# A change to a kernel

A Trainium2 kernel in raw Bass for eight cores. Each change is traced through the code before it is run; then its result is given, and at the end why.

## The inputs

From the reference program:

~~~python
D_MODEL = 2048
BATCH = 4
SEQ = 2048
DEPTH = 1
DEC_BATCH = 128
DEC_SEQ = 4
PAST_LEN = 16384
D_MIX = D_MODEL
D_POOL = D_MIX // 2
D_SSM = D_MIX - D_POOL
POOL_WINDOWS = (2, 4, 8, 16)
N_POOL_GROUPS = len(POOL_WINDOWS)
POOL_GROUP_DIM = D_POOL // N_POOL_GROUPS
POOL_BUF = max(POOL_WINDOWS) - 1
SSM_GROUP_CH = 16
N_SSM_GROUPS = D_SSM // SSM_GROUP_CH
SSM_STATE = 64
N_MEM = 256
N_XHEADS = 4
XHEAD_DIM = D_MODEL // N_XHEADS
D_FF = 5632
CONV_W = 3
CONV_BUF = CONV_W - 1
ALPHA = (2.0 * DEPTH) ** 0.25
BETA = (8.0 * DEPTH) ** -0.25
LN_EPS = 1e-5
~~~

The reference program's inputs, by name, type and shape, before any split over the cores:

~~~text
x_prompt: float32 [4, 2048, 2048]
x_sample: float32 [128, 4, 2048]
mem_prompt: float32 [4, 256, 2048]
state_pool: float32 [1, 128, 15, 1024]
state_ssm_re: float32 [1, 128, 64, 64]
state_ssm_im: float32 [1, 128, 64, 64]
state_conv: float32 [1, 128, 2, 5632]
cache_mem_k: float32 [1, 128, 256, 4, 512]
cache_mem_v: float32 [1, 128, 256, 4, 512]
w_in: float32 [1, 2048, 2048]
w_pool: float32 [1, 4, 256, 256]
pool_scale: float32 [1, 1024]
lambda_re: float32 [1, 64, 64]
lambda_im: float32 [1, 64, 64]
log_step: float32 [1, 64]
b_re: float32 [1, 64, 64, 16]
b_im: float32 [1, 64, 64, 16]
c_re: float32 [1, 64, 16, 64]
c_im: float32 [1, 64, 16, 64]
d_skip: float32 [1, 1024]
w_glu: float32 [1, 1024, 1024]
b_glu: float32 [1, 1024]
w_out: float32 [1, 2048, 2048]
ln1_g: float32 [1, 2048]
ln1_b: float32 [1, 2048]
w_q: float32 [1, 2048, 2048]
w_k: float32 [1, 2048, 2048]
w_v: float32 [1, 2048, 2048]
w_o: float32 [1, 2048, 2048]
ln2_g: float32 [1, 2048]
ln2_b: float32 [1, 2048]
w_gate: float32 [1, 2048, 5632]
w_up: float32 [1, 2048, 5632]
conv_w: float32 [1, 3, 5632]
conv_b: float32 [1, 5632]
w_down: float32 [1, 5632, 2048]
ln3_g: float32 [1, 2048]
ln3_b: float32 [1, 2048]
~~~

## The kernel

This version passes the check below. Parts that the changes do not touch are left out, as marked.

~~~python
import numpy as np
import contextlib
import concourse.bass as bass
import concourse.mybir as mybir
from concourse.bass_utils import run_bass_kernel_spmd
F32 = mybir.dt.float32
BF16 = mybir.dt.bfloat16
AF = mybir.ActivationFunctionType
ALU = mybir.AluOpType
AX = mybir.AxisListType
NCORES = 8
D = 2048
KC = 16
DP = 1024
G = 64
NST = 64
CH = 16
DFF = 5632
FC = 44
# ... lines 20 to 36 left out
NPW = 48
# ... lines 38 to 44 left out
OFF_UUP = 100352
OFF_BT = 104640
# ... lines 47 to 49 left out
OFF_E = 139520
OFF_XOWN = 165888
OFF_XT = 172288
OFF_LNT = 192800
# ... lines 54 to 57 left out
B_BF = 6
class Signals:
# ... lines 60 to 67 left out
    def up(self, name, key, by=1):
        s = self.sem(name)
        self.count[name] += by
        self.table[name, key] = self.count[name]
        return s, by
    def dma(self, name, key):
        return self.up(name, key, 16)
    def at(self, name, key):
        return self.sem(name), (1 if self.known is None else self.known[name, key])
# ... lines 77 to 84 left out
        self.bank, self.before, self.after, self.level, self.turn = [], [], [], {}, 0
# ... lines 86 to 93 left out
def build_program(nc, sig, io):
    def din(name, shape):
        io["ins"][name] = nc.dram_tensor(name, list(shape), F32, kind="ExternalInput").ap()
        return io["ins"][name]
    def dout(name, shape):
        return nc.dram_tensor(name, list(shape), F32, kind="ExternalOutput").ap()
    def sb(name, shape, dt, off):
        nbytes = int(np.prod(shape[1:])) * (2 if dt == BF16 else 4)
        assert off % 32 == 0 and off + nbytes <= SB_END, (name, off, nbytes)
        return nc.alloc_sbuf_tensor_at(name, list(shape), dt, offset=SB_BASE + off).ap()
    xp = din("xp", [8, 128, KC, 128])
    xo = din("xo", [8, 128, KC, 128])
# ... lines 106 to 113 stand in the diff
    ssm_in.update({n: din(n, [128, 32, CH]) for n in ("bre", "bim", "cre", "cim")})
    mvals = din("mvals", [128, NPW])
    cst_bf = din("cst_bf", [128, 320])
    dskT = din("dskT", [128, G])
    h0_d = din("h0", [128, 2, 32, 16])
    w_glu = din("w_glu", [2, 128, 8, 512])
    b_glu = din("b_glu", [128, 8])
    xr = din("xr", [128, KC, NCOL])
    w_out = din("w_out", [8, 128, KC, 256])
    ones_d = din("ones_bf", [128, 128])
    ln_d = {n: din(n, [128, KC]) for n in ("ln1_g", "ln1_b", "ln2_g", "ln2_b", "ln3_g", "ln3_b")}
    memT = din("memT", [128, KC, NMEM])
    w_k = din("w_k", [8, 128, KC, 256])
    w_v = din("w_v", [8, 128, KC, 256])
    w_q = din("w_q", [8, 128, KC, 256])
    w_o = din("w_o", [8, 128, KC, 256])
    kTs = din("kTs", [16, 128, KC, NMEM])
    vs = din("vs", [16, 128, 2, D])
    w_gate = din("w_gate", [22, 128, KC, 256])
# ... lines 133 to 142 stand in the diff
    p_mem_v = dout("p_mem_v", [2, 128, D])
    p_conv = dout("p_conv", [128, FC, 2])
    s_conv = dout("s_conv", [128, FC, 16, 2])
    yT = dout("yT", [128, KC, NCOL])
    PS = [nc.alloc_psum_tensor("psb%d" % i, [128, 512], F32).ap() for i in range(6)]
    PSBF = [nc.alloc_psum_tensor("psbf%d" % i, [128, 1024], BF16).ap() for i in range(2)]
    Xre = sb("Xre", [128, 32, 8, CH], BF16, 0)
    Xim = sb("Xim", [128, 32, 8, CH], BF16, 8192)
    Yre = sb("Yre", [128, 32, 17, CH], BF16, OFF_Y)
    Yim = sb("YimN", [128, 32, 17, CH], BF16, OFF_Y + 17408)
    A = [sb("A%d" % i, [128, 32, NPW], F32, OFF_Y + 6144 * i) for i in range(4)]
    PWre = sb("PWre", [128, 32, NPW], F32, 51200)
    PWim = sb("PWim", [128, 32, NPW], F32, 57344)
    UT = sb("UT", [128, G, 2, K1], BF16, OFF_UT)
    sm, o = {}, OFF_UT
    for n in ("bre", "bim", "cre", "cim", "BBre", "BBim", "ncim"):
        sm[n] = sb("sm_" + n, [128, 32, CH], F32, o); o += 2048
# ... lines 160 to 162 left out
    UUP = sb("UUP", [128, G, 8, CH], BF16, OFF_UUP)
    UUO = sb("UUO", [128, G, 8, CH], BF16, OFF_UUO)
    XPRE = [sb("XPRE%d" % i, [128, KC, 128], BF16, OFF_UUO + 4096 * i) for i in range(4)]
    WIS = [sb("WIS%d" % i, [128, KC, 512], BF16, OFF_WIS + 16384 * i) for i in range(2)]
    XOWN = sb("XOWN", [128, 8, KC, 128], BF16, OFF_XOWN)
    o = OFF_MISC
    XSH = sb("XSH", [128, KC, 96], BF16, o)
# ... lines 170 to 199 stand in the diff
    H0 = sb("H0", [128, 2, 32, 16], F32, o); o += 4096
# ... lines 201 to 206 stand in the diff
    o += 4096
    TMP = [sb("TMP%d" % par, [128, 2, 128], F32, o + 1024 * par) for par in range(2)]
    Z2 = sb("Z2", [MR, 8, 16, 8, CH], BF16, 161792)
# ... lines 210 to 213 left out
    BT = sb("BTt", [128, KC, NCOL], BF16, OFF_BT)
# ... lines 215 to 219 left out
    MT = sb("MT", [128, KC, NMEM], BF16, OFF_BT)
    STG = [sb("STG%d" % i, [128, 256], F32, OFF_BT + 8192 + 2048 * i) for i in range(2)]
# ... lines 222 to 227 left out
    GS = sb("GS", [128, 16, 6], F32, o); o += 384
    AS = sb("AS", [128, 16, 4], F32, o); o += 256
    CW = sb("CW", [128, FC, 4], F32, o); o += 704
    FL = sb("FL", [128, 1], F32, o)
    SCV = sb("SCV", [128, FC, 16, 2], F32, OFF_LNT)
    PCV = sb("PCV", [128, FC, 2], F32, OFF_LNT + 5632)
    SL = sb("SL", [128, NCOL], BF16, OFF_LNT + 5632 + 352)
    UE = [sb("UE%d" % i, [128, NCOL], BF16, OFF_LNT + 8768 + 2208 * i) for i in range(2)]
    ACTG = [sb("ACTG%d" % i, [128, 8, NCOL], BF16, OFF_BT + 17440 * i) for i in range(2)]
# ... lines 237 to 240 left out
    t_us = [tiles.new() for _ in range(2)]
    TR_ORDER = [("p", i) for i in range(8)] + [("o", i) for i in range(8)] + [("s", i) for i in range(2)]
    t_tr = {k: tiles.new(B_BF + i % 2) for i, k in enumerate(TR_ORDER)}
    t_p = {m: (tiles.new(), tiles.new(), tiles.new(drains=2)) for m in range(8)}
# ... lines 245 to 249 left out
    for q in range(16):
        if q + 1 < 16:
            plan_a1(q + 1)
        for g2 in (2 * q, 2 * q + 1):
            t_sp[g2] = tiles.new()
# ... lines 255 to 292 left out
    def n_f(gi):
        return 8 if gi < NGRP - 1 else FC - 8 * (NGRP - 1)
# ... lines 295 to 305 left out
    before = tiles.before
# ... lines 307 to 309 left out
    def full(t):
        return sig.sem("tile_full"), t + 1
# ... lines 312 to 317 left out
        return sig.up("bank%d_drained" % tiles.bank[t], t)
    def drained(t, n=None):
        v = tiles.after[t] if n is None else before[t] + n
# ... lines 321 to 331 stand in the diff
        w_free[key] = last_in.get(slot)
        last_in[slot] = last_tile
        w_view[key] = buf[:, 0:kcw * ncols].rearrange("p (k n) -> p k n", n=ncols)
    for m in range(8):
        plan_load("ip", m, ("ip", m), KC, 128, t_p[m][2])
    j = 0
    for b in range(2):
        plan_load("main", j, ("glu", b), 8, 512, t_glu[4 * b + 3][2]); j += 1
    for b in range(8):
        plan_load("main", j, ("out", b), KC, 256, t_out[2 * b + 1][2]); j += 1
    for b in range(8):
        plan_load("main", j, ("k", b), KC, 256, t_k[2 * b + 1]); j += 1
    for b in range(8):
        plan_load("main", j, ("v", b), KC, 256, t_v[b, 1]); j += 1
    for b in range(8):
        plan_load("main", j, ("q", b), KC, 256, t_q[2 * b + 1][2]); j += 1
    for q in range(16):
        i_last = 36 + 4 * q + 3
        plan_load("main", j, ("sk", q), KC, NMEM, t_s[i_last]); j += 1
        plan_load("main", j, ("sv", q), 2, D, t_o[i_last]); j += 1
    for b in range(8):
        plan_load("main", j, ("wo", b), KC, 256, t_wo[2 * b + 1][2]); j += 1
    last_in["3a"] = last_in["3b"] = last_in[3]
    for b in range(22):
        plan_load("gu", 2 * b, ("g", b), KC, 256, t_g[2 * b + 1][2])
        plan_load("gu", 2 * b + 1, ("u", b), KC, 256, t_up[2 * b + 1][2])
    j = 0
    for gi in range(NGRP):
        for nb in range(8):
            plan_load("dn", j, ("d", gi, nb), n_f(gi), 256, t_dn[gi, 2 * nb + 1][2]); j += 1
# ... lines 362 to 366 left out
    def pe_program(pe):
# ... lines 368 to 380 left out
        for half in range(2):
            t = t_us[half]
# ... lines 383 to 387 left out
        pe.wait_ge(*drained(t_u["o", 1, 7]))
        for src, i in TR_ORDER:
            t = t_tr[src, i]
# ... lines 391 to 398 stand in the diff
            else:
                U = UUP if src == "p" else UUO
                for k in range(8):
                    ins = pe.transpose(out=bank(t)[:, k * 128:(k + 1) * 128], in_=sc_view(U[:, 8 * i + k, :, :]), identity=IDB)
            ins.then_inc(*fill(t))
        for m in range(8):
            W = w_view["ip", m]
            pe.wait_ge(*w_ready(("ip", m)))
            ta, tb, tc = t_p[m]
            for t in t_p[m]:
# ... lines 409 to 418 left out
        def stage_a1(q):
            for par in range(2):
                pe.wait_ge(*free(t_b[q, par]))
            for gi in range(2):
                g2 = 2 * q + gi
                pe.wait_ge(*sig.at("d4", g2))
                for part, Xt in ((0, Xre), (1, Xim)):
                    for par in range(2):
                        ins = pe.matmul(out=bank(t_b[q, par])[:, gi * 256:(gi + 1) * 256], lhsT=sc_view(Xt[prow[par], g2, :, :]),
                                        rhs=D4[g2 % 4][prow[par], 4 * part:4 * part + 4, :].rearrange("p a n -> p (a n)"),
# ... lines 429 to 447 left out
        for i in (("o", 6), ("o", 7), ("s", 0), ("s", 1)):
            pe.wait_ge(*drained(t_tr[i]))
# ... lines 450 to 453 left out
        pe.wait_ge(*sig.at("wpl", 0))
        for m in range(8):
            g = m // 2
            if m % 2 == 0:
                pe.wait_ge(*sig.at("pt_done", 2 * g + 1))
            for t in t_wp[m]:
                pe.wait_ge(*free(t))
            for kc in range(2):
                for t, (c0, c1) in zip(t_wp[m], BLOCKS):
                    ins = pe.matmul(bank(t)[:, 0:c1 - c0], WPL[:, g, kc, (m % 2) * 128:(m % 2) * 128 + 128],
# ... lines 464 to 466 left out
        def stage_a2(q):
            for par in range(2):
                pe.wait_ge(*free(t_t[q, par]))
            for gi in range(2):
                g2 = 2 * q + gi
                for part, (Xt, Yt) in enumerate(((Xre, Yre), (Xim, Yim))):
                    for par in range(2):
                        ins = pe.matmul(out=bank(t_t[q, par])[:, gi * 256:(gi + 1) * 256], lhsT=sc_view(Xt[prow[par], g2, :, :]),
                                        rhs=sc_view(Yt[prow[par], g2, 0:16, :]), start=(part == 0), stop=(part == 1))
                        if gi == 1 and part == 1:
                            ins.then_inc(*fill(t_t[q, par]))
        def stage_b2(q):
# ... lines 479 to 485 left out
            for gi in range(2):
                g2 = 2 * q + gi
# ... lines 488 to 655 left out
    def evacuate(eng, is_act, out, src):
        if is_act:
            return eng.activation(out=out, in_=src, func=AF.Copy)
        return eng.tensor_copy(out=out, in_=src)
    def tr_copies(eng, me):
        eng.wait_ge(*sig.at("table_step", "last_y"))
        for n, (src, i) in enumerate(TR_ORDER):
            if (n % 2 == 0) != (me == "act"):
                continue
            t = t_tr[src, i]
# ... lines 666 to 672 left out
    def act_program(act):
# ... lines 674 to 681 left out
        for src, half, s8 in U_ORDER:
# ... lines 683 to 685 left out
            act.activation(out=U[:, 32 * half:32 * half + 32, s8, :], in_=bank(t).rearrange("p (g c) -> p g c", c=CH),
                           func=AF.Copy).then_inc(*drain(t))
        for half in range(2):
            t = t_us[half]
            act.wait_ge(*full(t))
            act.activation(out=UUs4[:, 32 * half:32 * half + 32, :], in_=bank(t)[0:64, :].rearrange("p (g c) -> p g c", c=CH),
                           func=AF.Copy).then_inc(*drain(t))
        tr_copies(act, "act")
        act.wait_ge(*sig.at("e_zero", 1))
        for m in range(8):
            ta, tb, _ = t_p[m]
            e0 = E[m % 2]
# ... lines 698 to 706 stand in the diff
                act.wait_ge(*full(t))
                act.activation(out=BCT[q % 2][par].rearrange("p g t n -> p (g t n)"), in_=bank(t), func=AF.Copy).then_inc(*drain(t))
        bct_copies(0)
        for q in range(16):
            if q + 1 < 16:
                bct_copies(q + 1)
            for g2 in (2 * q, 2 * q + 1):
                t = t_sp[g2]
                act.wait_ge(*full(t))
                act.activation(out=SP[:, g2, :, :], in_=bank(t)[:, 0:2 * K1].rearrange("p (r k) -> p r k", r=2),
                               func=AF.Copy).then_inc(*drain(t))
        act.wait_ge(*sig.at("psc", 0))
        for m in range(8):
            for t, (c0, c1) in zip(t_wp[m], BLOCKS):
                act.wait_ge(*full(t))
                act.activation(out=ABT[:, m, c0:c1], in_=bank(t)[:, 0:c1 - c0], func=AF.Copy, scale=PSC[:, m:m + 1]).then_inc(*drain(t))
        def t_copies(q):
            for par in range(2):
                t = t_t[q, par]
                act.wait_ge(*drained(t, 1))
                act.activation(out=TDO[q % 2][par][:, :, 128:256], in_=bank(t).rearrange("p (g n) -> p g n", g=2)[:, :, 128:256],
                               func=AF.Copy).then_inc(*drain(t))
        t_copies(0)
        for q in range(16):
            if q + 1 < 16:
                t_copies(q + 1)
            for par in range(2):
# ... lines 734 to 736 left out
                act.activation(out=zv, in_=bank(t)[0:MR, :].rearrange("p (g j c) -> p g j c", g=2, c=CH),
                               func=AF.Gelu_apprx_tanh).then_inc(*drain(t))
        for m in range(8):
            t = t_z[m, 0]
            act.wait_ge(*full(t))
            act.activation(out=ZT[:, m, 0:512].rearrange("p (j k) -> p j k", k=64),
                           in_=bank(t)[:, 0:8 * ZR].rearrange("p (j k) -> p j k", k=ZR)[:, :, 1:65], func=AF.Copy).then_inc(*drain(t))
# ... lines 744 to 753 left out
        def layer_norm(i, grid):
# ... lines 755 to 759 left out
            if i == 2:
                act.wait_ge(*sig.at("scv", 0))
                act.wait_ge(*sig.at("pcv", 0))
            inv = 1.0 / D
            for b, (c0, c1) in enumerate(BLOCKS):
# ... lines 765 to 767 left out
                act.activation(out=p1[:, 0:n], in_=p1[:, 0:n], func=AF.Copy, scale=inv).then_inc(*drain(s1[b]))
# ... lines 769 to 773 left out
            for kc in range(KC):
                TMPS = LNT[2] if kc % 2 == 0 else LNT[0]
                act.wait_ge(*drained(s2[2], 2 + kc))
                act.activation(out=RT[:, kc, :], in_=TMPS, func=AF.Identity, scale=GB[i][:, 0, kc:kc + 1],
                               bias=GB[i][:, 1, kc:kc + 1]).then_inc(*sig.up("ln_out_a", (i, kc)))
        act.wait_ge(*full(t_out[15][2]))
        layer_norm(0, t_out)
        for mo in range(16):
            t = t_k[mo]
            act.wait_ge(*full(t))
            act.activation(out=KT[:, mo, :], in_=bank(t)[:, 0:NMEM], func=AF.Copy).then_inc(*drain(t))
        for blk in range(8):
            for mt in range(2):
                t = t_v[blk, mt]
                act.wait_ge(*full(t))
                act.activation(out=VV[:, mt, blk * 256:(blk + 1) * 256], in_=bank(t)[:, 0:256], func=AF.Copy).then_inc(*drain(t))
        act.wait_ge(*sig.at("stg0", 15))
        act.wait_ge(*sig.at("stg1", 15))
        for mo in range(16):
            for t, (c0, c1) in zip(t_q[mo], BLOCKS):
                act.wait_ge(*full(t))
                act.activation(out=QT[:, mo, c0:c1], in_=bank(t)[:, 0:c1 - c0], func=AF.Copy, scale=SCALE).then_inc(*drain(t))
        for i in range(NA + 2):
# ... lines 797 to 804 left out
            if 0 <= i - 2 < NA:
# ... lines 806 to 812 left out
                act.activation(out=dst, in_=bank(t)[:, 0:512].rearrange("p (d k) -> p d k", d=4)[:, :, 0:n],
                               func=AF.Copy).then_inc(*drain(t))
        act.wait_ge(*full(t_wo[15][2]))
        layer_norm(1, t_wo)
        act.wait_ge(*sig.at("ln_out_a", (1, KC - 1)))
# ... lines 818 to 820 left out
        for f in range(FC):
# ... lines 822 to 824 left out
            if f >= 2:
                act.wait_ge(*sig.at("conv_t", (f - 2, "w0")))
            act.activation(out=ge[:, 0:364], in_=bank(ta)[:, 0:364], func=AF.Copy).then_inc(*drain(ta))
            act.wait_ge(*full(tb))
            act.activation(out=ge[:, 364:728], in_=bank(tb)[:, 0:364], func=AF.Copy).then_inc(*drain(tb))
            act.wait_ge(*full(tc))
            act.activation(out=ge[:, 728:C_SMP], in_=bank(tc)[:, 0:C_SMP - 728], func=AF.Copy).then_inc(*drain(tc))
            act.wait_ge(*full(t_up[f][0]))
            if f >= 2:
                act.wait_ge(*sig.at("act_g", f - 2))
            act.activation(out=ue[:, 0:364], in_=bank(t_up[f][0])[:, 0:364], func=AF.Copy).then_inc(*drain(t_up[f][0]))
# ... lines 836 to 842 stand in the diff
                act.wait_ge(*sig.at("silu", (f - 1, 0)))
            act.wait_ge(*sig.at("ge_halo", f))
            act.activation(out=CA, in_=ge[:, 0:C_SMP], func=AF.Identity, scale=w2, bias=bb).then_inc(*sig.up("conv_a", f))
            act.activation(out=AS, in_=GS[:, :, 2:6], func=AF.Identity, scale=w2, bias=bb).then_inc(*sig.up("conv_as", f))
            act.wait_ge(*sig.at("conv_t", (f, "w0")))
# ... lines 848 to 850 left out
            act.wait_ge(*sig.at("conv_t", (f, "s0")))
# ... lines 852 to 855 left out
    def dve_program(dve):
# ... lines 857 to 870 left out
        bi = MV.unsqueeze(1).to_broadcast([128, 32, NPW])
        tt(A[0], bc(sm["th"], NPW), bi, ALU.mult)
        step(tt(A[1], bc(sm["a"], NPW), bi, ALU.mult), "mag")
# ... lines 874 to 899 left out
        t1 = T[0][:, 0:512].rearrange("p (g c) -> p g c", c=CH)
        t2 = T[1][:, 0:512].rearrange("p (g c) -> p g c", c=CH)
        tt(t1, bc(sm["kre"], CH), sm["bre"], ALU.mult)
        step(tt(t2, bc(sm["kim"], CH), sm["bim"], ALU.mult))
        step(tt(sm["BBre"], t1, t2, ALU.subtract))
        tt(t1, bc(sm["kre"], CH), sm["bim"], ALU.mult)
        step(tt(t2, bc(sm["kim"], CH), sm["bre"], ALU.mult))
        step(tt(sm["BBim"], t1, t2, ALU.add))
        step(ts(sm["ncim"], sm["cim"], -1.0, ALU.mult))
        def powers_times(h, ns, i0, pairs, last):
            gs = slice(8 * h, 8 * h + 8)
            v1 = T[0][:, 0:8 * ns * CH].rearrange("p (g s c) -> p g s c", s=ns, c=CH)
            v2 = T[1][:, 0:8 * ns * CH].rearrange("p (g s c) -> p g s c", s=ns, c=CH)
            pre = PWre[:, gs, i0:i0 + ns].unsqueeze(3).to_broadcast([128, 8, ns, CH])
            pim = PWim[:, gs, i0:i0 + ns].unsqueeze(3).to_broadcast([128, 8, ns, CH])
            bs = lambda v: v[:, gs, :].unsqueeze(2).to_broadcast([128, 8, ns, CH])
# ... lines 916 to 924 left out
        for m in range(8):
            _, _, tc = t_p[m]
            nst = m // 2 + 1
            e0, es0 = E[m % 2], Es[m % 2]
            dve.wait_ge(*full(tc))
# ... lines 930 to 936 stand in the diff
            dve.tensor_copy(out=PPS[:, m, :], in_=e0[:, 1:16, 65]).then_inc(*sig.up("pps", m))
# ... lines 938 to 944 stand in the diff
            rw = 1.0 / float(1 << nst)
            dve.wait_ge(*sig.at("sum_" + me, (m, nst - 1, 1)))
            if m == 0:
                dve.wait_ge(*sig.at("invc", 0))
            def sub(out, a, e):
                return dve.scalar_tensor_tensor(out=out, in0=a, scalar=rw, in1=e, op0=ALU.mult, op1=ALU.subtract)
            sub(PT[:, m, 0:896].rearrange("p (s k) -> p s k", k=64), cur[:, 0:14, 2:66], e0[:, 0:14, 2:66])
# ... lines 952 to 958 stand in the diff
                              op=ALU.subtract).then_inc(*sig.up("pt_done", m))
        for hf in range(2):
# ... lines 961 to 963 left out
            dve.wait_ge(*(sig.at("hb", (0, 8)) if hf else sig.at("pt_done", 7)))
# ... lines 965 to 1038 left out
        def layer_norm(i, grid):
# ... lines 1040 to 1061 left out
            for kc in range(KC):
                TMPS = LNT[2] if kc % 2 == 0 else LNT[0]
                if kc >= 2:
                    dve.wait_ge(*sig.at("ln_out_a", (i, kc - 2)))
# ... lines 1066 to 1110 left out
        def stt(out, in0, sc, in1):
            return dve.scalar_tensor_tensor(out=out, in0=in0, scalar=sc, in1=in1, op0=ALU.mult, op1=ALU.add)
        dve.wait_ge(*sig.at("ln_out_a", (1, KC - 1)))
        dve.wait_ge(*sig.at("cw", 0))
        def conv(gi):
            for f in range(8 * gi, 8 * gi + n_f(gi)):
                tc = t_g[f][2]
                ge, ue = GE[f % 2], UE[f % 2]
                dve.wait_ge(*full(tc))
# ... lines 1120 to 1125 stand in the diff
                for t, (c0, c1) in list(zip(t_up[f], BLOCKS))[1:]:
                    dve.wait_ge(*full(t))
                    dve.tensor_copy(out=ue[:, c0:c1], in_=bank(t)[:, 0:c1 - c0]).then_inc(*drain(t))
# ... lines 1129 to 1135 left out
                stt(ca_end, pair(ge, 832, 65)[:, :, 0:64], w1, ca_end).then_inc(*sig.up("conv_t", (f, "w1")))
                dve.wait_ge(*sig.at("conv_t", (f, "w1")))
                stt(CA[:, 128:896], ge[:, 0:768], w0, CA[:, 128:896])
                ca_two = pair(CA, 0, 64)
# ... lines 1140 to 1146 stand in the diff
                dve.wait_ge(*sig.at("silu", (f, 1)))
                dve.wait_ge(*drained(t_up[f][0]))
                dve.wait_ge(*drained(t_up[f][2]))
# ... lines 1150 to 1167 left out
    def pool_sums(eng, me, m):
        cur, curs, ci = E[m % 2], Es[m % 2], m % 2
        base = 4 if me == "pool" else 2
        for st in range(m // 2 + 1):
            d = 1 << st
            ni = base if ci != base else base + 1
            nx, nxs = E[ni], Es[ni]
            if st:
                eng.wait_ge(*sig.at("sum_" + me, (m, st - 1, 0)))
            eng.tensor_tensor(out=nx[:, d:16, :], in0=cur[:, d:16, :], in1=cur[:, 0:16 - d, :], op=ALU.add)
            eng.tensor_tensor(out=nx[:, 0:d, 1:66], in0=cur[:, 0:d, 1:66], in1=cur[:, 16 - d:16, 0:65],
# ... lines 1179 to 1183 left out
            cur, curs, ci = nx, nxs, ni
# ... lines 1185 to 1211 left out
    def pool_program(pool):
        def load(key, src):
            if w_free[key] is not None:
                pool.wait_ge(*full(w_free[key]))
            pool.dma_start(out=w_view[key], in_=src, max_dma_last_dim=8192).then_inc(*sig.dma(w_slot[key], key))
        tt = lambda out, a, b, op: pool.tensor_tensor(out=out, in0=a, in1=b, op=op)
        pool.dma_start(out=XPRE[0], in_=xp[0], max_dma_last_dim=8192).then_inc(*sig.dma("xp0", 0))
        pool.dma_start(out=WIS[0], in_=w_in_s[0], max_dma_last_dim=8192).then_inc(*sig.dma("wis0", 0))
        for s8 in range(1, 4):
            pool.dma_start(out=XPRE[s8], in_=xp[s8], max_dma_last_dim=8192).then_inc(*sig.dma("xp%d" % s8, s8))
        pool.dma_start(out=WIS[1], in_=w_in_s[1], max_dma_last_dim=8192).then_inc(*sig.dma("wis1", 0))
        pool.dma_start(out=CST, in_=cst_bf).then_inc(*sig.dma("cst", 0))
        pool.dma_start(out=ONES, in_=ones_d).then_inc(*sig.dma("ones", 0))
# ... lines 1225 to 1235 left out
        for s8 in range(4, 8):
            pool.wait_ge(*full(t_u["p", 1, s8 - 4]))
            pool.dma_start(out=XPRE[s8 % 4], in_=xp[s8], max_dma_last_dim=8192).then_inc(*sig.dma("xp%d" % (s8 % 4), s8))
        for s8 in range(8):
            pool.dma_start(out=XOWN[:, s8], in_=xo[s8], max_dma_last_dim=8192).then_inc(*sig.dma("xo%d" % s8, 0))
        pool.dma_start(out=XSH, in_=xsh, max_dma_last_dim=8192).then_inc(*sig.dma("xsh", 0))
        load(("ip", 0), w_in_p[0])
# ... lines 1243 to 1279 stand in the diff
            if g2 >= 4:
# ... lines 1281 to 1286 stand in the diff
            hstep_n[0] += 1
            ins.then_inc(*sig.up("h0_step", k))
            pool.wait_ge(*sig.at("h0_step", k))
# ... lines 1290 to 1302 left out
        hstep(tt(H0, H0, SP[:, :, :, 128:K1].rearrange("p g r k -> p r g k"), ALU.add), "out")
        pool.wait_ge(*sig.at("hb", (1, 8)))
        CP = [t.rearrange("p g k -> p (g k)")[:, 0:480].rearrange("p (g b k) -> p g b k", b=4, k=15) for t in TQ]
# ... lines 1306 to 1313 stand in the diff
        load(("glu", 1), w_glu[1])
        pool.wait_ge(*full(t_z[7, 1]))
        for b in range(8):
            load(("out", b), w_out[b])
# ... lines 1318 to 1331 left out
        pool.dma_start(out=MT, in_=memT, max_dma_last_dim=8192).then_inc(*sig.dma("mem", 0))
        for b in range(8):
            load(("k", b), w_k[b])
        for b in range(8):
            load(("v", b), w_v[b])
        for b in range(8):
            load(("q", b), w_q[b])
        for q in range(16):
            load(("sk", q), kTs[q])
            load(("sv", q), vs[q])
        for b in range(8):
            load(("wo", b), w_o[b])
        layer_norm(1, t_wo)
        pool.wait_ge(*full(t_ln[1][1][2]))
        def gate_up(gi):
            for b in range(4 * gi, 4 * gi + n_f(gi) // 2):
                if b == 0:
                    load(("g", 0), w_gate[0])
                load(("u", b), w_up[b])
                if b + 1 < 22:
                    load(("g", b + 1), w_gate[b + 1])
        def down(gi):
            for nb in range(8):
                load(("d", gi, nb), w_down[gi, nb][:, 0:n_f(gi), :])
# ... lines 1356 to 1361 left out
    def sp_program(sp):
        for n in ("lstep", "lre", "lim"):
            sp.dma_start(out=sm[n], in_=ssm_in[n]).then_inc(*sig.dma("ld_" + n, 0))
        sp.dma_start(out=MV, in_=mvals).then_inc(*sig.dma("mv", 0))
        for n in ("bre", "bim", "cre", "cim"):
            sp.dma_start(out=sm[n], in_=ssm_in[n]).then_inc(*sig.dma("ld_" + n, 0))
        sp.dma_start(out=DSK, in_=dskT).then_inc(*sig.dma("dsk", 0))
        sp.dma_start(out=PSC, in_=pscale).then_inc(*sig.dma("psc", 0))
        sp.dma_start(out=BG, in_=b_glu).then_inc(*sig.dma("bglu", 0))
        for i in range(3):
            sp.dma_start(out=GB[i][:, 0, :], in_=ln_d["ln%d_g" % (i + 1)]).then_inc(*sig.dma("gb%d" % i, 0))
# ... lines 1373 to 1390 stand in the diff
        sp.dma_start(out=H0, in_=h0_d).then_inc(*sig.dma("h0", 0))
        sp.wait_ge(*sig.at("hb", (1, 8)))
        sp.dma_start(out=p_ssm, in_=HB[:, 8, :, :]).then_inc(*sig.dma("p_ssm", 0))
        sp.wait_ge(*sig.at("h0_step", "out"))
        sp.dma_start(out=s_ssm, in_=H0).then_inc(*sig.dma("s_ssm", 0))
        sp.wait_ge(*full(t_y[15, 1]))
        for q in range(4):
            sp.dma_start(out=RT[:, 4 * q:4 * q + 4, :], in_=xr[:, 4 * q:4 * q + 4, :]).then_inc(*sig.dma("xr%d" % q, 0))
        for mo in range(16):
            sp.wait_ge(*drained(t_k[mo]))
            sp.dma_start(out=p_mem_k[mo], in_=STG[mo % 2]).then_inc(*sig.dma("stg%d" % (mo % 2), mo // 2))
        for blk in range(8):
            for mt in range(2):
                sp.wait_ge(*drained(t_v[blk, mt]))
                sp.dma_start(out=p_mem_v[mt, :, blk * 256:(blk + 1) * 256],
                             in_=STG[mt]).then_inc(*sig.dma("stg%d" % mt, 8 + blk))
# ... lines 1407 to 1416 stand in the diff
        sp.dma_start(out=s_conv, in_=SCV).then_inc(*sig.dma("scv", 0))
# ... lines 1418 to 1424 stand in the diff
        def _(e):
            pe_program(e)
        @block.scalar
# ... lines 1428 to 1438 left out
def _tile_w(w, ncols):
    K, N = w.shape
    return np.ascontiguousarray(w.reshape(K // 128, 128, N // ncols, ncols).transpose(2, 1, 0, 3))
def _fm(v, nch):
    return np.ascontiguousarray(v.reshape(nch, 128).T)
def prep_shared(inp):
    sh = {}
    w_in = inp["w_in"][0]
    sh["w_in_p"] = _tile_w(w_in[:, :DP], 128)
    sh["w_in_s"] = _tile_w(w_in[:, DP:], 512)
    sh["w_pool"] = np.ascontiguousarray(inp["w_pool"][0].reshape(4, 2, 128, 256).transpose(0, 2, 1, 3))
    sh["pscale"] = _fm(inp["pool_scale"][0], 8)
    return sh
def _tokens(x):
    return np.ascontiguousarray(x.reshape(64, 2, 8, KC, 128).transpose(2, 4, 3, 1, 0).reshape(8, 128, KC, 128))
def prep_core(inp, c):
# ... lines 1455 to 1459 left out
    xs = inp["x_sample"][16 * c:16 * c + 16]
    smp = xs.transpose(2, 1, 0).reshape(KC, 128, NSMP)
# ... lines 1462 to 1471 stand in the diff
    return d
def prep_shared_ssm(inp):
    sh = {}
    pl = lambda a: np.ascontiguousarray(a.reshape(32, 2, 64, *a.shape[2:]).transpose(1, 2, 0, *range(3, a.ndim + 1))
                                        .reshape(128, 32, *a.shape[2:]))
    lre, lim = inp["lambda_re"][0], inp["lambda_im"][0]
    sh["lre"], sh["lim"] = pl(lre), pl(lim)
    sh["lstep"] = pl(np.broadcast_to(inp["log_step"][0][:, None], (G, NST)))
# ... lines 1480 to 1482 left out
    mv = np.concatenate([-np.arange(16), np.arange(17), 16 * np.arange(2, 17)]).astype(np.float32)
    sh["mvals"] = np.ascontiguousarray(np.broadcast_to(mv[None], (128, NPW)))
    ident = np.eye(128, dtype=np.float32)
    sidx = np.arange(128) // 16
    mask = (sidx[None, :] >= sidx[:, None]).astype(np.float32)
    i64 = np.concatenate([np.eye(64, dtype=np.float32)] * 2, 0)
    sh["cst_bf"] = np.ascontiguousarray(np.concatenate([ident, mask, i64], 1))
    dsk = inp["d_skip"][0].reshape(G, CH)
    sh["dskT"] = np.ascontiguousarray(np.tile(dsk.T, (8, 1)))
    return sh
def prep_core_ssm(inp, c):
    d = {}
    pl = lambda a: a.reshape(32, 2, 64, 16).transpose(1, 2, 0, 3).reshape(128, 32, 16)
    hre = inp["state_ssm_re"][0, 16 * c:16 * c + 16].transpose(1, 2, 0)
    him = inp["state_ssm_im"][0, 16 * c:16 * c + 16].transpose(1, 2, 0)
    d["h0"] = np.ascontiguousarray(np.stack([pl(hre), pl(him)], 1))
    return d
def prep_shared_rest(inp):
# ... lines 1501 to 1506 left out
    sh["ones_bf"] = np.ones((128, 128), np.float32)
    return sh
def _cols(own, smp, halo):
    F_ = own.shape[1]
    a = own.reshape(64, 16, F_).transpose(1, 0, 2)
    b = smp.transpose(1, 0, 2).reshape(NSMP, F_)
    return np.concatenate([a[0:14].reshape(896, F_), halo[0:1], a[14], halo[1:2], a[15], b], 0).T
def prep_core_rest(inp, c):
# ... lines 1515 to 1517 left out
    halo = xp[NOWN - 2:NOWN] if half == 1 else np.zeros((2, D), np.float32)
    xs = inp["x_sample"][16 * c:16 * c + 16]
    xr = _cols(own, xs, halo)
    d = {"xr": np.ascontiguousarray(xr.reshape(KC, 128, NCOL).transpose(1, 0, 2))}
    return d
def uncols(a):
    a = a.T
    s = np.concatenate([a[0:896].reshape(14, 64, -1), a[None, 897:961], a[None, 962:1026]], 0)
    own = s.transpose(1, 0, 2).reshape(NOWN, -1)
    smp = a[C_SMP:].reshape(4, 16, -1).transpose(1, 0, 2)
# ... lines 1528 to 1533 left out
def prep_core_attn(inp, c):
# ... lines 1535 to 1537 left out
    d["memT"] = np.ascontiguousarray(mem.T.reshape(KC, 128, NMEM).transpose(1, 0, 2))
    ck = inp["cache_mem_k"][0, 16 * c:16 * c + 16].reshape(16, NMEM, D)
    d["kTs"] = np.ascontiguousarray(ck.transpose(0, 2, 1).reshape(16, KC, 128, NMEM).transpose(0, 2, 1, 3))
    cv = inp["cache_mem_v"][0, 16 * c:16 * c + 16].reshape(16, 2, 128, D)
    d["vs"] = np.ascontiguousarray(cv.transpose(0, 2, 1, 3))
    return d
def prep_shared_ffn(inp):
# ... lines 1545 to 1547 left out
    wd = inp["w_down"][0].reshape(FC, 128, 8, 256)
    wdp = np.zeros((NGRP * 8, 128, 8, 256), np.float32)
    wdp[:FC] = wd
    sh["w_down"] = np.ascontiguousarray(wdp.reshape(NGRP, 8, 128, 8, 256).transpose(0, 3, 2, 1, 4))
    cw = np.concatenate([inp["conv_w"][0], inp["conv_b"][0][None]], 0)
    sh["convw"] = np.ascontiguousarray(cw.reshape(4, FC, 128).transpose(2, 1, 0))
    return sh
# ... lines 1555 to 1561 stand in the diff
def build_once(known):
    nc = bass.Bass("TRN2", target_bir_lowering=False)
    io = {"ins": {}}
    with contextlib.ExitStack() as stack:
        sig = Signals(nc, stack, known)
# ... lines 1567 to 1574 left out
def kernel(**inputs):
# ... lines 1576 to 1581 left out
    for c in range(NCORES):
# ... lines 1583 to 1585 left out
        in_maps.append({k: np.ascontiguousarray(v, dtype=np.float32) for k, v in d.items() if k in ins})
    res = run_bass_kernel_spmd(nc, in_maps, core_ids=list(range(NCORES))).results
    B, S = 4, 2048
    y_p = np.zeros((B, S, D), np.float32)
    y_s = np.zeros((128, 4, D), np.float32)
    p_pool = np.zeros((1, B, 15, DP), np.float32)
    p_re = np.zeros((1, B, G, NST), np.float32)
    p_im = np.zeros((1, B, G, NST), np.float32)
    p_conv = np.zeros((1, B, 2, DFF), np.float32)
    p_mk = np.zeros((1, B, NMEM, NH, HD), np.float32)
    p_mv = np.zeros((1, B, NMEM, NH, HD), np.float32)
    s_pool = np.zeros((1, 128, 15, DP), np.float32)
    s_re = np.zeros((1, 128, G, NST), np.float32)
    s_im = np.zeros((1, 128, G, NST), np.float32)
    s_conv = np.zeros((1, 128, 2, DFF), np.float32)
    for c in range(NCORES):
        o = {k: np.asarray(v) for k, v in res[c].items()}
        b, half = c // 2, c % 2
        yT = o["yT"].transpose(1, 0, 2).reshape(D, NCOL)
        own, smp = uncols(yT)
# ... lines 1606 to 1612 stand in the diff
        s_conv[0, qs] = o["s_conv"].transpose(2, 3, 1, 0).reshape(16, 2, DFF)
        if half == 1:
            p_pool[0, b] = o["p_pool"].transpose(2, 1, 0).reshape(15, DP)
            ps_ = o["p_ssm"].reshape(2, 64, 2, 32)
            p_re[0, b] = ps_[:, :, 0].transpose(2, 0, 1).reshape(G, NST)
            p_im[0, b] = ps_[:, :, 1].transpose(2, 0, 1).reshape(G, NST)
            p_conv[0, b] = o["p_conv"].transpose(2, 1, 0).reshape(2, DFF)
            p_mk[0, b] = o["p_mem_kT"].reshape(D, NMEM).T.reshape(NMEM, NH, HD)
            p_mv[0, b] = o["p_mem_v"].reshape(NMEM, D).reshape(NMEM, NH, HD)
    return (y_p, y_s, p_pool, p_re, p_im, p_conv, p_mk, p_mv, s_pool, s_re, s_im, s_conv)
~~~

## The check

Each version is built for the chip and then run in the instruction-level simulator with its race detector on. The run must end, and the outputs must be finite and agree with the reference within bounds. A version can fail by a data race, a semaphore race, a deadlock, NaN or inf, wrong values, a read of memory that it has not written, or a refusal by the build. The simulator fills memory that was never written with NaN and refuses most reads of bytes that still belong to an earlier tile.

## Change 1, to the kernel above

~~~diff
--- before.py
+++ after.py
@@ -106,8 +106,8 @@
     xsh = din("xsh", [128, KC, 96])
     w_in_s = din("w_in_s", [2, 128, KC, 512])
     w_in_p = din("w_in_p", [8, 128, KC, 128])
-    poolT = din("poolT", [8, 128, 16, 15])
-    invc = din("invc", [128, 8, 16])
+    poolT = din("poolT", [128, 8, 16, 15])
+    invc = din("invc", [128, 4, 16])
     w_pool = din("w_pool", [4, 128, 2, 256])
     pscale = din("pscale", [128, 8])
     ssm_in = {n: din(n, [128, 32]) for n in ("lre", "lim", "lstep")}
@@ -133,10 +133,10 @@
     w_up = din("w_up", [22, 128, KC, 256])
     w_down = din("w_down", [NGRP, 8, 128, 8, 256])
     convw = din("convw", [128, FC, 4])
-    convT = din("convT", [FC, 128, 16, 2])
+    convT = din("convT", [128, FC, 16, 2])
     flag = din("flag", [128, 1])
     p_pool = dout("p_pool", [128, 8, 15])
-    s_pool = dout("s_pool", [8, 128, 16, 15])
+    s_pool = dout("s_pool", [128, 8, 16, 15])
     p_ssm = dout("p_ssm", [128, 2, 32])
     s_ssm = dout("s_ssm", [128, 2, 32, 16])
     p_mem_k = dout("p_mem_kT", [KC, 128, NMEM])
@@ -170,30 +170,32 @@
     HB = sb("HB", [128, 9, 2, 32], F32, o); o += 3072
     DSK = sb("DSK", [128, G], F32, o); o += 256
     COEF = sb("COEF", [128, 32, 8], F32, o); o += 1024
-    MV = sb("MV", [128, NPW], F32, o); o += 192
     PSC = sb("PSC", [128, 8], F32, o); o += 32
     UUs4 = sb("UUs4", [64, G, CH], BF16, o)
     SG = [sb("SG%d" % i, [128, 512], BF16, o + 1024 * i) for i in range(2)]
     D4 = [sb("D4%d" % i, [128, 8, 64], BF16, o + 1024 * i) for i in range(2)]
-    D4 += [sb("D4%d" % i, [128, 8, 64], BF16, 112832 + 1024 * (i - 2)) for i in range(2, 4)]
+    D4 += [sb("D4%d" % i, [128, 8, 64], BF16, OFF_UUP + 1024 * (i - 2)) for i in range(2, 4)]
     o += 2048
     BCT = [[sb("BCT%d%d" % (i, par), [128, 2, 2, 128], BF16, o + 2048 * i + 1024 * par) for par in range(2)] for i in range(2)]
-    WIP = [sb("WIP%d" % i, [128, KC, 128], BF16, (o, 104640, 108736)[i]) for i in range(3)]
+    WIP = [sb("WIP%d" % i, [128, KC, 128], BF16, (o, OFF_BT)[i]) for i in range(2)]
     o += 4096
     PPS = sb("PPS", [128, 8, 15], F32, o); o += 480
     L16 = sb("L16", [128, 4, 32], F32, o); o += 512
     L256 = sb("L256", [128, 4, 32], F32, o); o += 512
     BG = sb("BGLU", [128, 8], F32, o); o += 32
+    MV = sb("MV", [128, NPW], F32, o)
+    INVC = sb("INVC", [128, 4, 16], F32, o); o += 256
     assert o <= 211072
     CST = sb("CST", [128, 320], BF16, 211072)
     IDB, MASK, I64R = CST[:, 0:128], CST[:, 128:256], CST[:, 256:320]
+    UUsQ = sb("UUsQ", [16, 4, G, CH], BF16, OFF_E)
     UUs = sb("UUs", [16, G, 4, CH], BF16, OFF_E + 2 * 4224)
-    E = [sb("E%d" % i, [128, 16, 66], F32, OFF_E + i * 4224 if i < 4 else 112832 + (i - 4) * 4224) for i in range(6)]
-    o = OFF_E + 4 * 4224
-    Es = [sb("Es%d" % i, [128, 16, 19], F32, o + i * 1216 if i < 4 else 161792 + (i - 4) * 1216) for i in range(6)]
-    INVC = sb("INVC", [128, 8, 16], F32, o + 4 * 1216)
+    o = OFF_BT + 4096
+    PH = sb("PH", [128, 8, 16, 15], F32, o); o += 7680
+    E = [sb("E%d" % i, [128, 16, 66], F32, (OFF_E, OFF_E + 4224, OFF_E + 8448, OFF_E + 12672, o, OFF_UUP)[i]) for i in range(6)]
+    o += 4224
+    Es = [sb("Es%d" % i, [128, 16, 19], F32, OFF_E + 16896 + i * 1216 if i < 5 else o) for i in range(6)]
     PT = sb("PT", [128, 8, NCOL], BF16, OFF_BT + 8 * NCOL * 2)
-    WPL = sb("WPL", [128, 4, 2, 256], BF16, OFF_UUP)
     ABT = sb("ABT", [128, KC, NCOL], BF16, OFF_BT)
     SP = sb("SP", [128, 32, 2, K1], F32, 161792)
     o = OFF_E
@@ -201,6 +203,7 @@
     TQ = [sb("TQ%d" % i, [128, 32, 16], F32, o + 2048 * i) for i in range(3)]; o += 6144
     TS = [sb("TS%d" % i, [128, 2, 16, 8], F32, o + 1024 * i) for i in range(2)]; o += 2048
     CC = [sb("CC%d" % i, [128, 8, 4, 15], F32, o + 1920 * i) for i in range(2)]; o += 3840
+    WPL = sb("WPL", [128, 4, 2, 256], BF16, o)
     o = OFF_BT + 8 * NCOL * 2
     SBF = sb("SBF", [128, 2, 32, MR], BF16, o); o += 10368
     TDO = [[sb("TDO%d%d" % (i, par), [128, 2, 256], BF16, o + 2048 * i + 1024 * par) for par in range(2)] for i in range(2)]
@@ -321,11 +324,11 @@
         return sig.sem("bank%d_drained" % tiles.bank[t]), v
     w_slot, w_free, w_view, last_in = {}, {}, {}, {}
     def plan_load(ring, i, key, kcw, ncols, last_tile):
-        slot = {"main": i % 4, "gu": i % 3, "dn": "3" + "ab"[i % 2], "ip": "p%d" % (i % 3)}[ring]
+        slot = {"main": i % 4, "gu": i % 3, "dn": "3" + "ab"[i % 2], "ip": "p%d" % (i % 2)}[ring]
         if ring == "dn":
             buf = WS[3][:, 2048 * (i % 2):2048 * (i % 2) + 2048]
         elif ring == "ip":
-            buf = WIP[i % 3].rearrange("p k n -> p (k n)")
+            buf = WIP[i % 2].rearrange("p k n -> p (k n)")
         else:
             buf = WS[slot]
         w_slot[key] = "ws%s_loaded" % slot
@@ -391,8 +394,7 @@
             if before[t]:
                 pe.wait_ge(*free(t))
             if src == "s":
-                for q in range(4):
-                    pe.wait_ge(*sig.at("uus%d" % q, 0))
+                pe.wait_ge(*sig.at("uus_turned", 0))
                 for k in range(32):
                     ins = pe.transpose(out=bank(t)[64:128, k * 16:(k + 1) * 16], in_=sc_view(UUs[:, 32 * i + k, :, :]),
                                        identity=IDB[0:16, 0:16])
@@ -698,9 +700,15 @@
             act.wait_ge(*full(ta))
             if m >= 2:
                 act.wait_ge(*sig.at("pt_done", m - 2))
+            else:
+                act.wait_ge(*sig.at("hist", 0))
+            act.activation(out=Es[m % 2][:, :, 0:15], in_=PH[:, m], func=AF.Copy).then_inc(*sig.up("es_hist", m))
             act.activation(out=e0[:, 0:8, 2:66], in_=bank(ta).rearrange("p (s k) -> p s k", k=64), func=AF.Copy).then_inc(*drain(ta))
             act.wait_ge(*full(tb))
             act.activation(out=e0[:, 8:16, 2:66], in_=bank(tb).rearrange("p (s k) -> p s k", k=64), func=AF.Copy).then_inc(*drain(tb))
+            act.wait_ge(*drained(t_p[m][2]))
+            act.wait_ge(*sig.at("es_hist", m))
+            act.activation(out=PH[:, m], in_=Es[m % 2][:, :, 4:19], func=AF.Copy).then_inc(*sig.up("es_rolled", m))
         def bct_copies(q):
             for par in range(2):
                 t = t_b[q, par]
@@ -836,7 +844,7 @@
             act.wait_ge(*drained(tc, 1))
             act.activation(out=ge[:, 896:C_SMP:65], in_=ge[:, 896:C_SMP:65], func=AF.Copy, scale=FL[:, 0:1]).then_inc(*sig.up("ge_halo", f))
             act.activation(out=PCV[:, f, :], in_=ge[:, 960:C_SMP:65], func=AF.Copy).then_inc(*sig.up("pcv_done", f))
-            act.wait_ge(*drained(tc, 2))
+            act.wait_ge(*drained(tc))
             act.activation(out=SCV[:, f, :, :], in_=GS[:, :, 4:6], func=AF.Copy).then_inc(*sig.up("scv_done", f))
             w0, w1, w2, bb = (CW[:, f, jj:jj + 1] for jj in range(4))
             if f >= 1:
@@ -930,7 +938,7 @@
             dve.wait_ge(*sig.at("e_zero", 2))
             if m >= 2:
                 dve.wait_ge(*sig.at("pt_done", m - 2))
-                dve.wait_ge(*sig.at("spool%d" % (m % 2), m - 2))
+                dve.wait_ge(*sig.at("es_rolled", m - 2))
             dve.tensor_copy(out=e0[:, :, 0:2], in_=bank(tc)[:, 64:96].rearrange("p (s k) -> p s k", k=2)).then_inc(*drain(tc))
             dve.tensor_copy(out=es0[:, :, 15:19], in_=smp_iq(bank(tc)[:, 0:64])).then_inc(*drain(tc))
             dve.wait_ge(*drained(t_p[m][1]))
@@ -938,7 +946,7 @@
             me, base = ("pool", 4) if m in POOL_M else ("dve", 2)
             if me == "dve":
                 dve.wait_ge(*drained(tc))
-                dve.wait_ge(*sig.at("pool_hist%d" % (m % 2), m))
+                dve.wait_ge(*sig.at("es_hist", m))
                 pool_sums(dve, "dve", m)
             ci = base if nst % 2 == 1 else base + 1
             cur, curs = E[ci], Es[ci]
@@ -952,7 +960,7 @@
             sub(PT[:, m, 896:C_SMP].rearrange("p (s k) -> p s k", k=65), cur[:, 14:16, 1:66], e0[:, 14:16, 1:66])
             sub(PT[:, m, C_SMP:NCOL].rearrange("p (i q) -> p q i", q=16), curs[:, :, 15:19], es0[:, :, 15:19])
             tmpc = curs[:, :, 0]
-            dve.tensor_tensor(out=tmpc, in0=cur[:, :, 2], in1=INVC[:, m, :], op=ALU.mult).then_inc(*sig.up("first_sum", m))
+            dve.tensor_tensor(out=tmpc, in0=cur[:, :, 2], in1=INVC[:, m // 2, :], op=ALU.mult).then_inc(*sig.up("first_sum", m))
             dve.wait_ge(*sig.at("first_sum", m))
             dve.tensor_tensor(out=PT[:, m, 0:896:64], in0=tmpc[:, 0:14], in1=e0[:, 0:14, 2], op=ALU.subtract)
             dve.tensor_tensor(out=PT[:, m, 897:C_SMP:65], in0=tmpc[:, 14:16], in1=e0[:, 14:16, 2],
@@ -1120,6 +1128,9 @@
                 dve.wait_ge(*drained(tc, 1))
                 if f >= 1:
                     dve.wait_ge(*sig.at("conv_as", f - 1))
+                if f == 0:
+                    dve.wait_ge(*sig.at("conv_hist", 0))
+                dve.tensor_copy(out=GS[:, :, 0:2], in_=SCV[:, f, :, :])
                 dve.tensor_copy(out=GS[:, :, 2:6], in_=smp_iq(bank(tc)[:, 298:362])).then_inc(*drain(tc))
                 if f >= 2:
                     dve.wait_ge(*sig.at("act_g", f - 2))
@@ -1140,7 +1151,7 @@
                 stt(ca_two, pair(ge, 896, 65)[:, :, 0:64], w0, ca_two)
                 stt(ca_end, pair(ge, 768, 64), w0, ca_end).then_inc(*sig.up("conv_t", (f, "w0")))
                 dve.wait_ge(*sig.at("conv_as", f))
-                dve.wait_ge(*sig.at("conv_hist", f))
+                dve.wait_ge(*drained(tc))
                 stt(AS, GS[:, :, 1:5], w1, AS).then_inc(*sig.up("conv_t", (f, "s1")))
                 dve.wait_ge(*sig.at("conv_t", (f, "s1")))
                 stt(AS, GS[:, :, 0:4], w0, AS).then_inc(*sig.up("conv_t", (f, "s0")))
@@ -1243,37 +1254,36 @@
         pool.wait_ge(*sig.at("table_step", "last_y"))
         pool.memset(UT[:, :, 0, 128:K1], 0.0).then_inc(*sig.up("ut_zero", 0))
         pool.memset(UT[0:64, :, 1, 128:K1], 0.0).then_inc(*sig.up("ut_zero", 1))
-        pool.wait_ge(*full(t_us[1]))
-        for i in (0, 1, 4, 5):
+        for i in range(4):
+            pool.wait_ge(*sig.at("uus%d" % i, 0))
+        pool.tensor_copy(out=UUs, in_=UUsQ.rearrange("p i g c -> p g i c")).then_inc(*sig.up("uus_turned", 0))
+        pool.wait_ge(*sig.at("uus_turned", 0))
+        for i in (0, 1):
             pool.memset(Es[i], 0.0)
         for i in (0, 1):
             ins = pool.memset(E[i], 0.0)
         ins.then_inc(*sig.up("e_zero", 1))
-        pool.wait_ge(*full(t_tr["p", 7]))
+        pool.wait_ge(*full(t_tr["o", 7]))
         load(("ip", 1), w_in_p[1])
-        load(("ip", 2), w_in_p[2])
-        pool.dma_start(out=WPL, in_=w_pool.rearrange("b p k n -> p b k n")).then_inc(*sig.dma("wpl", 0))
         pool.wait_ge(*full(t_tr["s", 1]))
-        for i in (2, 3):
+        for i in (2, 3, 4, 5):
             pool.memset(Es[i], 0.0)
         for i in (2, 3, 4, 5):
             ins = pool.memset(E[i], 0.0)
         ins.then_inc(*sig.up("e_zero", 2))
         for m in range(8):
-            if 2 < m + 2 < 8:
-                load(("ip", m + 2), w_in_p[m + 2])
+            if 1 < m + 1 < 8:
+                load(("ip", m + 1), w_in_p[m + 1])
             if m in POOL_M:
                 pool.wait_ge(*sig.at("e_zero", 2))
                 pool.wait_ge(*drained(t_p[m][1]))
                 pool.wait_ge(*drained(t_p[m][2]))
-                pool.wait_ge(*sig.at("pool_hist%d" % (m % 2), m))
+                pool.wait_ge(*sig.at("es_hist", m))
                 if m > 1:
                     pool.wait_ge(*sig.at("pt_done", m - 2))
                 pool_sums(pool, "pool", m)
         pool.wait_ge(*sig.at("l_mats", 0))
         pool.wait_ge(*sig.at("cst", 0))
-        for i in range(4):
-            pool.wait_ge(*sig.at("uus%d" % i, 0))
         for g2 in range(32):
             if g2 == 2:
                 pool.wait_ge(*sig.at("pt_done", POOL_M[-1]))
@@ -1281,6 +1291,10 @@
                 pool.wait_ge(*full(t_b[(g2 - 4) // 2, 1]))
             tt(D4[g2 % 4], COEF[:, g2, :].unsqueeze(2).to_broadcast([128, 8, 64]),
                I64R.unsqueeze(1).to_broadcast([128, 8, 64]), ALU.mult).then_inc(*sig.up("d4", g2))
+            if g2 == 6:
+                pool.wait_ge(*sig.at("pt_done", 7))
+                pool.wait_ge(*sig.at("es_rolled", 7))
+                pool.dma_start(out=WPL, in_=w_pool.rearrange("b p k n -> p b k n")).then_inc(*sig.dma("wpl", 0))
         hstep_n = [0]
         def hstep(ins, key=None):
             k = key or hstep_n[0]
@@ -1306,8 +1320,6 @@
         for gr in range(4):
             states(pool, "pool", 1, CP, gr)
         pool.wait_ge(*sig.at("s_ssm", 0))
-        pool.wait_ge(*sig.at("spool0", 6))
-        pool.wait_ge(*sig.at("spool1", 7))
         pool.wait_ge(*sig.at("sbf_im", 3))
         pool.wait_ge(*sig.at("sbf_re", 3))
         load(("glu", 0), w_glu[0])
@@ -1373,18 +1385,12 @@
             sp.dma_start(out=GB[i][:, 1, :], in_=ln_d["ln%d_b" % (i + 1)]).then_inc(*sig.dma("gb%d" % i, 1))
         sp.wait_ge(*drained(t_us[1]))
         for i in range(4):
-            sp.dma_start(out=UUs[:, :, i, :], in_=UUs4[16 * i:16 * i + 16, :, :]).then_inc(*sig.dma("uus%d" % i, 0))
+            sp.dma_start(out=UUsQ[:, i, :, :], in_=UUs4[16 * i:16 * i + 16, :, :]).then_inc(*sig.dma("uus%d" % i, 0))
         sp.dma_start(out=INVC, in_=invc).then_inc(*sig.dma("invc", 0))
-        sp.wait_ge(*sig.at("e_zero", 1))
-        for m in range(8):
-            es0 = Es[m % 2]
-            if m >= 2:
-                sp.wait_ge(*sig.at("pt_done", m - 2))
-                sp.wait_ge(*sig.at("spool%d" % (m % 2), m - 2))
-            sp.dma_start(out=es0[:, :, 0:15], in_=poolT[m]).then_inc(*sig.dma("pool_hist%d" % (m % 2), m))
-            sp.wait_ge(*sig.at("pool_hist%d" % (m % 2), m))
-            sp.wait_ge(*drained(t_p[m][2]))
-            sp.dma_start(out=s_pool[m], in_=es0[:, :, 4:19]).then_inc(*sig.dma("spool%d" % (m % 2), m))
+        sp.wait_ge(*full(t_tr["o", 7]))
+        sp.dma_start(out=PH, in_=poolT).then_inc(*sig.dma("hist", 0))
+        sp.wait_ge(*sig.at("es_rolled", 7))
+        sp.dma_start(out=s_pool, in_=PH).then_inc(*sig.dma("spool", 0))
         sp.wait_ge(*sig.at("pps", 7))
         sp.dma_start(out=p_pool, in_=PPS).then_inc(*sig.dma("ppool", 0))
         sp.wait_ge(*sig.at("pt_done", 7))
@@ -1407,10 +1413,7 @@
         sp.wait_ge(*sig.at("ln_out_p", (1, KC - 1)))
         sp.dma_start(out=CW, in_=convw).then_inc(*sig.dma("cw", 0))
         sp.dma_start(out=FL, in_=flag).then_inc(*sig.dma("fl", 0))
-        for f in range(FC):
-            if f:
-                sp.wait_ge(*sig.at("conv_t", (f - 1, "s0")))
-            sp.dma_start(out=GS[:, :, 0:2], in_=convT[f]).then_inc(*sig.dma("conv_hist", f))
+        sp.dma_start(out=SCV, in_=convT).then_inc(*sig.dma("conv_hist", 0))
         sp.wait_ge(*sig.at("pcv_done", FC - 1))
         sp.dma_start(out=p_conv, in_=PCV).then_inc(*sig.dma("pcv", 0))
         sp.wait_ge(*sig.at("scv_done", FC - 1))
@@ -1418,7 +1421,7 @@
         for q in range(4):
             sp.wait_ge(*sig.at("ln_out_a", (2, 4 * q + 3)))
             sp.dma_start(out=yT[:, 4 * q:4 * q + 4, :], in_=RT[:, 4 * q:4 * q + 4, :]).then_inc(*sig.dma("yT%d" % q, 0))
-        for n in ("spool0", "spool1", "ppool", "p_ssm", "s_ssm", "stg0", "stg1", "pcv", "scv", "yT0", "yT1", "yT2", "yT3"):
+        for n in ("spool", "ppool", "p_ssm", "s_ssm", "stg0", "stg1", "pcv", "scv", "yT0", "yT1", "yT2", "yT3"):
             sp.wait_ge(*sig.total(n))
     with nc.Block() as block:
         @block.tensor
@@ -1462,10 +1465,10 @@
     halo = pre[NOWN - 32:].reshape(2, 16, D).transpose(2, 1, 0).reshape(KC, 128, 32)
     d["xsh"] = np.ascontiguousarray(np.concatenate([smp, halo], 2).transpose(1, 0, 2))
     sp = inp["state_pool"][0, 16 * c:16 * c + 16]
-    d["poolT"] = np.ascontiguousarray(sp.transpose(2, 0, 1).reshape(8, 128, 16, 15))
-    invc = np.zeros((128, 8, 16), np.float32)
-    for m in range(8):
-        w = 2 << (m // 2)
+    d["poolT"] = np.ascontiguousarray(sp.transpose(2, 0, 1).reshape(8, 128, 16, 15).transpose(1, 0, 2, 3))
+    invc = np.zeros((128, 4, 16), np.float32)
+    for m in range(4):
+        w = 2 << m
         for s in range(16):
             invc[:, m, s] = 1.0 / (min(s + 1, w) if half == 0 else w)
     d["invc"] = invc
@@ -1555,7 +1558,7 @@
 def prep_core_ffn(inp, c):
     d = {}
     sc = inp["state_conv"][0, 16 * c:16 * c + 16]
-    d["convT"] = np.ascontiguousarray(sc.transpose(2, 0, 1).reshape(FC, 128, 16, 2))
+    d["convT"] = np.ascontiguousarray(sc.transpose(2, 0, 1).reshape(FC, 128, 16, 2).transpose(1, 0, 2, 3))
     d["flag"] = np.full((128, 1), float(c % 2), np.float32)
     return d
 _BUILT = {}
@@ -1606,7 +1609,7 @@
         y_p[b, half * NOWN:(half + 1) * NOWN] = own
         y_s[16 * c:16 * c + 16] = smp
         qs = slice(16 * c, 16 * c + 16)
-        s_pool[0, qs] = o["s_pool"].transpose(2, 3, 0, 1).reshape(16, 15, DP)
+        s_pool[0, qs] = o["s_pool"].transpose(2, 3, 1, 0).reshape(16, 15, DP)
         ss = o["s_ssm"].reshape(2, 64, 2, 32, 16)
         s_re[0, qs] = ss[:, :, 0].transpose(3, 2, 0, 1).reshape(16, G, NST)
         s_im[0, qs] = ss[:, :, 1].transpose(3, 2, 0, 1).reshape(16, G, NST)
~~~

### Trace

1. Hunks in order.
- DRAM: `poolT`, `s_pool`, `convT` become partition-major; `invc` shrinks to 4 rows.
- SBUF: `MV` moves and shares an offset with `INVC`. `D4[2..3]` and `E[5]` go to `OFF_UUP`. `WIP` goes from three slots to two. New `UUsQ` and `PH`; `E[4]`, `Es[4]`, `Es[5]` and `WPL` move.
- `plan_load`: the "ip" ring is modulo 2.
- PE: source "s" waits `uus_turned`.
- ACT: `es_hist` and `es_rolled` copies; the SCV copy waits all drains of `tc`.
- DVE: waits become `es_rolled`, `es_hist`, `drained(tc)`; `INVC[:, m // 2]`; GS history is copied from SCV.
- Pool: UUs turned on chip, new memset order, `ip` loads one ahead, `WPL` loaded at g2 = 6, `spool0/1` waits removed.
- SP: one DMA into `PH`, one out (`spool`), one into `SCV`.
- Host: layouts follow.

2. Space in the misc area. From XSH/HB the sizes are 3072 + 256 + 1024 + 32 + 2048 + 4096 + 480 + 512 + 512 + 32 + 256 = 12320. `OFF_MISC` is left out. `XOWN` ends at 165888 + 32768 = 198656; starting there gives 210976, below the assert's 211072. The old sum was 64 less. The offsets printed stay multiples of 32.

3. Map of the lower area, with NCOL = 1026 + 64 = 1090.
- E5: 100352 to 104576.
- WIP1: 104640 to 108736.
- PH: 108736 to 116416.
- E4: 116416 to 120640.
- Es5: 120640 to 121856.
- PT: starts at 104640 + 17440 = 122080.

None of these overlap each other. UUP covers 100352 to 116736, so WIP1, PH, E4 and E5 wait for its readers. PH and WIP1 wait `full(t_tr["o", 7])`, behind every "p" and "o" transpose; E4, E5 and Es5 are cleared after `full(t_tr["s", 1])`.

4. Does INVC's DMA overwrite MV too soon? DVE reads MV up to the step keyed "mag". SP writes INVC after `drained(t_us[1])`, an ACT increment. Whether ACT waits "mag" before its U copies lies in left-out lines 674 to 681; that place stays open.

5. UUsQ takes 139520 to 147712; UUs starts at 147968. Pool waits `uus0..3`, copies, waits `uus_turned`, then clears E0 and E1 over UUsQ. PE waits `uus_turned` before reading UUs. E2 and E3, which cover UUs, are cleared only after `t_tr["s", 1]`. D4[0..1] share bytes with UUs4, whose readers are those same DMAs, already waited for by Pool. These accesses are ordered.

6. The ip ring by hand. ip0 goes to slot 0 and ip1 to slot 1. At m = 1 Pool loads ip2 into slot 0 after `full(t_p[0][2])`; at m = 3, ip4 after `t_p[2]`; at m = 6, ip7 into slot 1 after `t_p[5]`. At m = 7 nothing is loaded. Every load is issued one trip before its own sums, so no wait cycle appears here.

7. The Es cycle. At m = 0 ACT waits `hist` and `e_zero` 1, writes `Es[0][:, :, 0:15]`, drains ta and tb, then waits `drained(t_p[0][2])` and its own `es_hist`, and copies columns 4:19 to `PH[:, 0]`. DVE's two tc drains come after `e_zero` 2 and do not need `es_rolled` 0. At m = 2 DVE waits `pt_done` 0 and `es_rolled` 0 before rewriting columns 15:19. At m = 7 it waits for `es_rolled` 5. Both summing engines wait `es_hist`. There is no cycle; the reads follow the writes.

8. WPL: H0 at 139520 (4096 bytes), TQ 6144, TS 2048 and CC 3840 put WPL at 155648 to 159744, over E3's tail and Es0 to Es2. Its DMA waits `pt_done` 7 and `es_rolled` 7, which come after DVE's and ACT's last uses. D4[2..3] over E5 wait `pt_done` for `POOL_M[-1]`. `INVC[:, m // 2]` has four rows and the host fills `w = 2 << m`; the values match the old rows.

9. SCV. SP loads it after `ln_out_p` (1, 15). Whether that also follows ACT's last LNT read rests on left-out Pool lines. DVE waits `conv_hist` at f = 0, copies GS 0:2, then 2:6 with the tc drain. ACT overwrites `SCV[:, f]` only after `drained(tc)`, and DVE's first GS read also waits `drained(tc)`. f = 43 repeats this.

10. Now the outgoing side of PH. The read is `sp.dma_start(out=s_pool, in_=PH)`, issued after `es_rolled` 7 and raising "spool". Who waits for that count before bytes 108736 to 116416 are written again? The next writer is ACT: `act.activation(out=ABT[:, m, c0:c1], ...)`, with ABT at OFF_BT = 104640 and 2180 bytes per row. Row m = 0 ends at 106820. Row 1 is 106820 to 109000 and enters PH; row 5 ends at 117720, past its end. Rows 1 to 5 therefore rewrite the whole of PH.

11. What precedes the ABT write? ACT waits `psc` and `full(t_wp[m])`. PE's t_wp waits, among others, `wpl`, `pt_done`, `free(t)` and transpose drains, plus left-out lines. WPL's DMA waits `es_rolled` 7, the same event that releases the spool DMA, so it shows only that PH was written, not that it was read out. The name "spool" is new in this change, so no unchanged left-out line can wait on it; the only printed wait is SP's final `sig.total(n)`. Pool's former `spool0`/`spool1` waits are gone, and they stood before the glu load only.

12. Could queue order stand in? SP issues spool, p_pool and H0 in turn, but issue is not completion. The Trainium skill's page "DMA: Bandwidth & Descriptors" says DMA engines finish independently and gives the completion semaphore as the ordering an author has. No printed wait between H0's load and t_wp exists either. In time, many a1 and b1 stages lie between, so stale values are unlikely; the pair is nonetheless unordered.

13. Weighing. The unordered pair is SP's DMA read of PH against ACT's ABT rows 1 to 5, and it is present on every schedule. Steps 4 and 9 hold lesser open places, of the same kind if they fail. No deadlock, shape refusal or unwritten read was found. The forecast is that the race detector reports the PH read against the ABT write.

Verdict before the run: it fails with a data race (chance of passing: 17 in 100).

### Result

The version failed with a data race.

~~~text
RaceCondition: Single-core race (core 0)
WRITE(ABT_123) without proper synchronization with prior op READ(PH_109) that updates spool to 16, but this WRITE only waited on spool >= 0. The prior op is SDMA packets on HWDGE queue of SP (qSPDynamicHW) engines 0,1,2,3,4,5,6,7,8,9,10,11,12,13,14,15 (#23 on engine 0).
Prior Instruction I-23737 :  SP DMACopy out=[dt.float32@s_pool_set:[[1920, 128], [1, 1920]]] in=[dt.float32@PH_109_set:[[1920, 128], [1, 1920]]] queue=qSPDynamicHW mode=Copy oob_is_err=True cce_op=AluOpType.bypass single_packet=False ant_dge_precooked=True  update:S[spool]+=16
Current Instruction I-15559 : ACT Activation out=[dt.bfloat16@ABT_123_set+1818:[[17440, 128], [1, 362]]] in=[dt.float32@psb1_set:[[512, 128], [1, 362]], 0, dt.float32@PSC_86_set+1:[[8, 128], [1, 1]], 0] func=ActivationFunctionType.Copy  update:S[bank1_drained]++1
~~~

## Trying a fix

Steps 10 to 12 found this fault: `spool` is PH_109's outgoing read, and ABT_123 at +1818 is row 1, column 728, whose last bytes enter PH. ACT must wait for `spool`. Step 9's open place, SCV over LNT, gets ACT's own count too.

~~~diff
--- before.py
+++ after.py
@@ -725,4 +725,5 @@
                                func=AF.Copy).then_inc(*drain(t))
         act.wait_ge(*sig.at("psc", 0))
+        act.wait_ge(*sig.at("spool", 0))
         for m in range(8):
             for t, (c0, c1) in zip(t_wp[m], BLOCKS):
@@ -1414,4 +1415,5 @@
         sp.dma_start(out=CW, in_=convw).then_inc(*sig.dma("cw", 0))
         sp.dma_start(out=FL, in_=flag).then_inc(*sig.dma("fl", 0))
+        sp.wait_ge(*sig.at("ln_out_a", (1, KC - 1)))
         sp.dma_start(out=SCV, in_=convT).then_inc(*sig.dma("conv_hist", 0))
         sp.wait_ge(*sig.at("pcv_done", FC - 1))
~~~

ACT now passes the full 16 of `spool` before any ABT row, so rows 1 to 5 follow the PH read. SP's spool DMA needs only `es_rolled` 7, which ACT raised earlier, so no wait cycle arises. The second wait counts ACT's last LNT read of layer norm 1 and depends on nothing from SP after it. Space is unchanged. The remaining risk is a later fault hidden by this one, chiefly among left-out users of the moved buffers. Chance of passing: 80 in 100.

The patched version passed the check.

The run confirms that the `spool` wait ends the reported race and that no other fault shows; the patched version was not run on a chip. The patch cures the fault and keeps the change, giving up ABT copies before the spool DMA completes and the SCV load before ACT's `ln_out_a` (1, 15). "needs only `es_rolled` 7" leaves out SP's earlier waits, such as `full(t_tr["o", 7])`. The SCV hunk rests on left-out Pool lines; no run tested it alone, so its need is unproven.

## Why change 1 failed

The deciding rule is in the code and the message: an overwrite must follow the completion of the read, not the event that released it. The Trainium skill's page "DMA: Bandwidth & Descriptors" says that only the full increment shows a transfer finished. Before the change s_pool left from Es, which lies outside ABT, and waits on `spool0` and `spool1` guarded reuse.

A chip is exposed too: a late DMA would send ABT bytes to s_pool, though many stages lie between, so it is improbable (not run).

The trace in hindsight. The forecast was right, and steps 10 and 11 decided it; row 1 at 106820 to 109000 recounts correctly. Step 2 assumed where `OFF_MISC` stands, and steps 4 and 9 rested on left-out lines; step 12's "stale values are unlikely" is a judgement of timing. The patched version passes the build's space asserts, which settles step 2's fit, and shows no race over MV in step 4. Step 9's doubt is not settled for the failing version: the patched version adds a wait on `ln_out_a` before SCV is loaded, and no run was made without that wait once `spool` was mended.

To carry over. When a change stages an output in a new buffer and sends it out by one DMA, find the next writer of those bytes under any other name and look for what proves that DMA complete, first of all a wait on its completion semaphore, by that writer or by work that it is ordered after; a wait on the event that released the DMA does not serve.
